# A change to a kernel

A Trainium2 kernel in raw Bass. Each change is traced through the code before it is run; then its result is given, and at the end why.

## The inputs

From the reference program:

~~~python
D_MODEL = 2048
BATCH = 1
SEQ = 256
DEPTH = 1
N_MIXERS = 2
GM_WIDTH = D_MODEL
GM_GROUPS = 8
GM_GROUP_DIM = GM_WIDTH // GM_GROUPS
GM_CHUNK = 128
NSA_HEAD_DIM = 128
NSA_HEADS = D_MODEL // NSA_HEAD_DIM
NSA_KV_HEADS = 4
NSA_GQA = NSA_HEADS // NSA_KV_HEADS
CMP_LEN = 32
CMP_STRIDE = 16
SEL_BLK = 64
SEL_TOPN = 16
SEL_LOCAL = 2
WINDOW = 512
Q_BLK = 128
FORCE = 1.0e4
NSA_Q_DIM = NSA_HEADS * NSA_HEAD_DIM
NSA_KV_DIM = NSA_KV_HEADS * NSA_HEAD_DIM
NSA_IN_DIM = NSA_Q_DIM + 6 * NSA_KV_DIM + 3 * NSA_HEADS
N_GROUPS = 4
EXP_PER_GROUP = 8
N_EXPERTS = N_GROUPS * EXP_PER_GROUP
TOP_K = 2
D_EXPERT = 512
MOE_BLK = 256
EPS = 1e-6
NEG = -1e30
kernel_name = "hybrid_gmlp_nsa_hmoe"
_drawn_inputs = setup_inputs
def setup_inputs(seed: int = 0) -> dict:
    key = jax.random.key(seed)
    keys = list(jax.random.split(key, 32))
    def nrm(shape, scale):
        return jax.random.normal(keys.pop(), shape, jnp.float32) * scale
    n_a = (DEPTH + N_MIXERS - 1) // N_MIXERS
    n_b = DEPTH // N_MIXERS
    Dh = NSA_HEAD_DIM
    return {
        "x": nrm((BATCH, SEQ, D_MODEL), 1.0),
        "norm_mix": 1.0 + nrm((DEPTH, D_MODEL), 0.02),
        "norm_ffn": 1.0 + nrm((DEPTH, D_MODEL), 0.02),
        "norm_final": 1.0 + nrm((D_MODEL,), 0.02),
        "a_w_in": nrm((n_a, D_MODEL, 2 * GM_WIDTH), D_MODEL ** -0.5),
        "a_ln_g": 1.0 + nrm((n_a, GM_WIDTH), 0.02),
        "a_ln_b": nrm((n_a, GM_WIDTH), 0.02),
        "a_w_s": nrm((n_a, GM_GROUPS, GM_CHUNK, GM_CHUNK), GM_CHUNK ** -0.5),
        "a_b_s": 1.0 + nrm((n_a, GM_GROUPS, GM_CHUNK), 0.02),
        "a_w_out": nrm((n_a, GM_WIDTH, D_MODEL), GM_WIDTH ** -0.5),
        "b_w_in": nrm((n_b, D_MODEL, NSA_IN_DIM), D_MODEL ** -0.5),
        "b_ck_pe": nrm((n_b, CMP_LEN, Dh), 0.1),
        "b_ck_w1": nrm((n_b, CMP_LEN * Dh, Dh), (CMP_LEN * Dh) ** -0.5),
        "b_ck_w2": nrm((n_b, Dh, Dh), Dh ** -0.5),
        "b_cv_pe": nrm((n_b, CMP_LEN, Dh), 0.1),
        "b_cv_w1": nrm((n_b, CMP_LEN * Dh, Dh), (CMP_LEN * Dh) ** -0.5),
        "b_cv_w2": nrm((n_b, Dh, Dh), Dh ** -0.5),
        "b_w_out": nrm((n_b, NSA_Q_DIM, D_MODEL), NSA_Q_DIM ** -0.5),
        "r_w_group": nrm((DEPTH, D_MODEL, N_GROUPS), D_MODEL ** -0.5),
        "r_b_group": nrm((DEPTH, N_GROUPS), 0.01),
        "r_w_exp": nrm((DEPTH, D_MODEL, N_EXPERTS), D_MODEL ** -0.5),
        "r_b_exp": nrm((DEPTH, N_EXPERTS), 0.01),
        "e_w_gate": nrm((DEPTH, N_EXPERTS, D_MODEL, D_EXPERT), D_MODEL ** -0.5),
        "e_w_up": nrm((DEPTH, N_EXPERTS, D_MODEL, D_EXPERT), D_MODEL ** -0.5),
        "e_w_down": nrm((DEPTH, N_EXPERTS, D_EXPERT, D_MODEL), D_EXPERT ** -0.5),
    }
def setup_inputs(seed=0):
    import zlib
    import numpy as np
    out = dict(_drawn_inputs(seed))
    spreads = {}
    factors = {'norm_final': 7.455,
     'a_ln_g': 20.812,
     'a_ln_b': 18.211,
     'a_b_s': 10.853,
     'r_b_group': 20.909,
     'r_b_exp': 16.46,
     'norm_ffn': 6.285}
    for name, (base, spread) in spreads.items():
        noise = np.random.default_rng([zlib.crc32(name.encode()), seed]).standard_normal(out[name].shape)
        drawn = base * np.exp(spread * noise) if base else spread * noise
        out[name] = jnp.asarray(drawn.astype(out[name].dtype))
    for name, factor in factors.items():
        out[name] = (out[name] * factor).astype(out[name].dtype)
    return out
~~~

## The kernel

This version passes the check below. Parts that the changes do not touch are left out, as marked.

~~~python
from contextlib import ExitStack
import concourse.bass as bass
from concourse import mybir
F32 = mybir.dt.float32
F32R = mybir.dt.float32r
I32 = mybir.dt.int32
BF16 = mybir.dt.bfloat16
ALU = mybir.AluOpType
ACT = mybir.ActivationFunctionType
AX_X = mybir.AxisListType.X
P = 128
EPS = 1e-6
CAP = 32
BIG = 1.0e30
def hybrid_layer(nc, x, norm_mix, norm_ffn, norm_final, w_in, ln_g, ln_b, w_s, b_s, w_out,
                 r_w_group, r_b_group, r_w_exp, r_b_exp, e_gate, e_up, e_down, out):
    _, T, D = x.shape
    NT = T // P
    KD = D // P
    NBLK = 512
    NB = D // NBLK
    GRP = w_s.shape[1]
    GD = D // GRP
    NGRP = r_w_group.shape[2]
    NEXP = r_w_exp.shape[2]
    EPG = NEXP // NGRP
    NR = NGRP + NEXP
    FE = e_gate.shape[3]
    FT = FE // P
    NC = 12
    KC = 4
    HC = 8
    NQ = P // CAP
    MAXP = T // CAP
    assert (NT, KD, NB, FT, NQ, GD, NGRP * EPG) == (2, 16, 4, 4, 4, 256, NEXP)
    with ExitStack() as ctx:
        def sem(name):
            return ctx.enter_context(nc.semaphore(name))
        def sb(name, shape, dt=F32, stack=ctx):
            return stack.enter_context(nc.sbuf_tensor(name, shape, dt))
        ring = sb("ring", [P, NC, 2048])
        h = sb("h", [P, NT, D])
        v = sb("v", [P, NT, D])
        ident = sb("ident", [P, P])
        iota_cap = sb("iota_cap", [P, CAP])
        before = sb("before", [P, P], BF16)
        ones_bf = sb("ones_bf", [P, P], BF16)
        ones = sb("ones", [P, P])
        w_router = sb("w_router", [P, KD, NR])
# ... lines 50 to 67 left out
        rstd_x, rms_x, ssq_x, rstd_v, std_v = (rows[:, i, :] for i in range(5))
        rstd_h, rms_h, ssq_h, rstd_o, rms_o, ssq_o = (rows[:, i, :] for i in range(5, 11))
        with ExitStack() as mixer:
            xT_hi = sb("xT_hi", [P, KD, T], F32R, mixer)
            xT_lo = sb("xT_lo", [P, KD, T], F32R, mixer)
            w_raw = sb("w_raw", [P, 4, 2, NBLK], F32, mixer)
            w_hi = sb("w_hi", [P, 2, 2, NBLK], F32R, mixer)
            w_lo = sb("w_lo", [P, 2, 2, NBLK], F32R, mixer)
            u = sb("u", [P, 2, NT, NBLK], F32, mixer)
        acc = sb("acc", [P, NT, D])
        g_final = sb("g_final", [P, D])
        xe = sb("xe", [P, NBLK])
        xeT = sb("xeT", [P, KC, NQ, CAP])
        gu = sb("gu", [P, 256])
        silu_g = sb("silu_g", [P, 2, 2 * CAP])
        hT = sb("hT", [P, 2, 2 * CAP])
        y = sb("y", [P, D])
        scatT = sb("scatT", [P, NT, P])
        y_x = sb("y_x", [CAP, D])
        scatT_x = sb("scatT_x", [CAP, NT, P])
        scat = sb("scat", [P, NT, P])
        scat_x = sb("scat_x", [P, NT, CAP])
        sel = sb("sel", [P, NT, CAP])
        iota_pass = sb("iota_pass", [P, CAP])
        lg = sb("lg", [P, NT, NR])
        rt = sb("rt", [P, 12, NT, NEXP])
        rc = sb("rc", [P, 8, NT])
        rx = sb("rx", [P, 4, NEXP])
        ws_raw = ring[:, 9, 0:GRP * P].rearrange("p (g s) -> p g s", g=GRP)
        ws_T = ring[:, 9, GRP * P:2 * GRP * P].rearrange("p (g s) -> p g s", g=GRP)
        g_ln, b_ln = ring[:, 10, :], ring[:, 11, :]
        h_T = v[:, :, :].rearrange("p a (b t) -> p (a b) t", t=T)
        bank = [ctx.enter_context(nc.psum_tensor(f"bank{i}", [P, NBLK], F32)) for i in range(8)]
        Z = [[bank[0], bank[1]], [bank[2], bank[3]]]
        X = bank[4:8]
        L = bank[6:8]
        R = bank[4]
        COUNTS = slice(128, 128 + NEXP)
        O = bank[0:4]
        XE, GU, TR, Y = bank[4], bank[5], bank[6], bank[7]
        x_in = [sem(f"x_in{q}") for q in range(NB)]
        raw_in = [sem(f"raw_in{s}") for s in range(4)]
        chunk_in = [sem(f"chunk_in{c}") for c in range(NC)]
        cols_in, cols_ps, cols_done = sem("cols_in"), sem("cols_ps"), sem("cols_done")
        ws_in, router_in, ln_in, final_in = sem("ws_in"), sem("router_in"), sem("ln_in"), sem("final_in")
        consts, ws_masked = sem("consts"), sem("ws_masked")
        xt_ps, xt_hi, xt_lo = sem("xt_ps"), sem("xt_hi"), sem("xt_lo")
        hi_done, lo_done, w_used = sem("hi_done"), sem("lo_done"), sem("w_used")
        v_ready, u_ready, y_done = sem("v_ready"), sem("u_ready"), sem("y_done")
        ln_step, ln_done, var_done, std_done = sem("ln_step"), sem("ln_done"), sem("var_done"), sem("std_done")
        wst_ps, wst_done = sem("wst_ps"), sem("wst_done")
        sv_ps, sv_done = sem("sv_ps"), sem("sv_done")
        yt_ps, yt_hi, yt_lo = sem("yt_ps"), sem("yt_hi"), sem("yt_lo")
        sumsq_x_done, rms_x_done, rstd_x_done = sem("sumsq_x_done"), sem("rms_x_done"), sem("rstd_x_done")
        h_done, sumsq_h_done = sem("h_done"), sem("sumsq_h_done")
        ht_ps, ht_act, ht_dve = sem("ht_ps"), sem("ht_act"), sem("ht_dve")
        router_w_ready, count_f_ready = sem("router_w_ready"), sem("count_f_ready")
        ssq_h_done, rms_h_done = sem("ssq_h_done"), sem("rms_h_done")
# ... lines 126 to 131 left out
        chunk_used, no_more_passes = sem("chunk_used"), sem("no_more_passes")
        out_ready_act, acc_g_done = sem("out_ready_act"), sem("acc_g_done")
        ssq_o_done, ssq_o_sum, rms_o_done, rstd_o_done, out_ready, out_stored = (
            sem("ssq_o_done"), sem("ssq_o_sum"), sem("rms_o_done"), sem("rstd_o_done"), sem("out_ready"), sem("out_stored"))
        class PassSems:
            def __init__(self, s):
# ... lines 138 to 152 left out
                self.o_free = sem(f"o_free{s}")
        first, extra = PassSems(""), PassSems("_x")
        def adds_done(n_scatters):
            return n_scatters * NT * NB + NB
        def w_in_half(col, hc):
            return w_in[0, hc * 2 * P:(hc + 1) * 2 * P, bass.ds(col, NBLK)].rearrange("(j p) n -> p j n", p=P)
        def w_out_half(col, hc):
            return w_out[0, hc * 2 * P:(hc + 1) * 2 * P, col:col + NBLK].rearrange("(j p) n -> p j n", p=P)
        def expert_chunk(e, c):
            if c < 8:
                w, k = (e_gate, e_up)[c % 2], c // 2
                return w[0, e, k * KC * P:(k + 1) * KC * P, :].rearrange("(j p) n -> p j n", p=P)
            return e_down[0, e, (c - 8) * P:(c - 7) * P, :]
        def ring_slot(c):
            return ring[:, c, :].rearrange("p (j n) -> p j n", j=KC) if c < 8 else ring[:, c, :]
        def experts(eng, run_pass, scatter, after_extra, at_start=None, before_extra=None):
            with eng.Fori(0, NEXP // NQ) as g:
                for q in range(NQ):
                    e = NQ * g + q
                    count = eng.value_load(count_i[0:1, bass.ds(e, 1)], min_val=0, max_val=T)
                    if at_start is not None:
                        with eng.If(count <= CAP):
                            at_start()
                        with eng.Else():
                            eng.nop()
                    run_pass(first, e, q, e, g)
                    with eng.If(count > CAP):
                        eng.wait_ge(extra_ready, 1)
                        eng.wait_ge(first.y, e + 1)
                        eng.wait_ge(first.o_free, NT * NB * g + NB)
                        n_extra = eng.value_load(extra_i[0:1, bass.ds(e, 1)], min_val=1, max_val=MAXP - 1)
                        n_before = eng.value_load(extra_before_i[0:1, bass.ds(e, 1)], min_val=0,
                                                  max_val=T * 2 // CAP)
                        if before_extra is not None:
                            before_extra()
                        with eng.Fori(0, n_extra) as i:
                            run_pass(extra, n_before + i, 0, e, None)
                            scatter(extra, n_before + i)
                        eng.wait_ge(extra.o_free, adds_done(n_before + n_extra))
                        after_extra()
                    with eng.Else():
                        eng.nop()
                scatter(first, g)
        block = ctx.enter_context(nc.Block())
        @block.sync
        def _(sp):
            def load_half(src, n, hc, fresh=False):
                if not fresh:
                    sp.wait_ge(lo_done, HC * n + hc - 3)
                sp.dma_start(w_raw[:, hc % 4, :, :], src).then_inc(raw_in[hc % 4], 16)
            def load_first_expert(c):
                sp.dma_start(ring_slot(c), expert_chunk(0, c)).then_inc(chunk_in[c], 16)
            for q in range(NB):
                cols = slice(q * NBLK, (q + 1) * NBLK)
                sp.dma_start(h[:, :, cols], x[0, :, cols].rearrange("(t p) d -> p t d", p=P)).then_inc(x_in[q], 16)
                load_half(w_in_half(D, q), 0, q, fresh=True)
            for n in range(2 * NB):
                col = D + n * NBLK if n < NB else (n - NB) * NBLK
                for hc in range(4 if n == 0 else 0, HC):
                    load_half(w_in_half(col, hc), n, hc)
                load_first_expert(n)
            for n in range(NB):
                for hc in range(HC):
                    load_half(w_out_half(n * NBLK, hc), 2 * NB + n, hc)
                c = 2 * NB + n
                if c == 9:
                    sp.wait_ge(sv_ps, NT * GRP // 2)
                if c == 10:
                    sp.wait_ge(ln_done, NT * NB)
                load_first_expert(c)
            sp.wait_ge(w_used, 3 * NB * HC)
            sp.dma_start(g_final[:, :], norm_final.rearrange("(a d) -> a d", a=1).partition_broadcast(P)
                         ).then_inc(final_in, 16)
            with sp.Fori(1, NEXP) as e:
                for c in range(NC):
                    if c == 0:
                        sp.wait_ge(no_more_passes, e)
                    if c in (6, 7):
                        sp.wait_ge(first.gu_ps, e)
                    elif c == NC - 1:
                        sp.wait_ge(first.y_ps, e)
                    else:
                        sp.wait_ge(chunk_used, (NC - 3) * (e - 1) + (c // 2 * 2 + 2 if c < 6 else c - 1))
                    sp.dma_start(ring_slot(c), expert_chunk(e, c)).then_inc(chunk_in[c], 16)
            for t in range(NT):
                for j in range(2):
                    sp.wait_ge((out_ready, out_ready_act)[j], t + 1)
                    cols = slice(j * D // 2, (j + 1) * D // 2)
                    sp.dma_start(out[0, t * P:(t + 1) * P, cols], acc[:, t, cols]).then_inc(out_stored, 16)
            sp.wait_ge(out_stored, 16 * NT * 2)
        @block.gpsimd
        def _(pool):
            pool.memset(ones[:, :], 1.0).then_inc(p_step, 1)
# ... lines 246 to 249 left out
            pool.dma_start(ws_raw, w_s[0].rearrange("g t s -> t g s")).then_inc(ws_in, 16)
            pool.dma_start(w_router[:, :, 0:NGRP], r_w_group[0].rearrange("(k p) n -> p k n", p=P)).then_inc(router_in, 16)
            pool.dma_start(w_router[:, :, NGRP:NR], r_w_exp[0].rearrange("(k p) n -> p k n", p=P)).then_inc(router_in, 16)
            pool.dma_start(b_router[:, 0:NGRP], r_b_group.partition_broadcast(P)).then_inc(router_in, 16)
            pool.dma_start(b_router[:, NGRP:NR], r_b_exp.partition_broadcast(P)).then_inc(router_in, 16)
            pool.dma_start(g_ln, ln_g.partition_broadcast(P)).then_inc(ln_in, 16)
            pool.dma_start(b_ln, ln_b.partition_broadcast(P)).then_inc(ln_in, 16)
            pool.affine_select(out=before[:, :], in_=ones[:, :], compare_op=ALU.is_gt, fill=0.0, base=0,
                               pattern=[[1, P]], channel_multiplier=-1).then_inc(consts, 1)
            pool.memset(ones_bf[:, :], 1.0).then_inc(consts, 1)
            pool.iota(iota_cap[:, :], pattern=[[1, CAP]], base=0, channel_multiplier=0,
                      allow_small_or_imprecise_dtypes=True).then_inc(consts, 1)
            pool.iota(iota_e[:, :, :], pattern=[[0, NT], [1, NEXP]], base=0, channel_multiplier=0,
                      allow_small_or_imprecise_dtypes=True).then_inc(consts, 1)
            pool.wait_ge(router_in, 16 * 4)
            pool.wait_ge(cols_done, 1)
# ... lines 266 to 268 left out
            pool.affine_select(out=ws_raw, in_=ws_raw, compare_op=ALU.is_ge, fill=0.0, base=0,
                               pattern=[[0, GRP], [-1, P]], channel_multiplier=1).then_inc(ws_masked, 1)
            pool.wait_ge(w_used, 3 * NB * HC)
            pool.wait_ge(h_done, NB * NT)
            for t in range(NT):
                pool.tensor_copy(acc[:, t, :], h[:, t, :]).then_inc(acc_init, 1)
            steps = [1]
            def then_step(ins):
                ins.then_inc(p_step, 1)
                steps[0] += 1
                pool.wait_ge(p_step, steps[0])
# ... lines 280 to 295 left out
        IDENT_READY, ALL_CONSTS = 2, 6
        @block.scalar
        def _(act):
            act.dma_start(col_rows[0:KD, :], norm_mix.rearrange("a (k p) -> (a k) p", p=P)).then_inc(cols_in, 16)
            act.dma_start(col_rows[KD:2 * KD, :], norm_ffn.rearrange("a (k p) -> (a k) p", p=P)).then_inc(cols_in, 16)
            act.dma_start(col_rows[2 * KD:2 * KD + GRP, :], b_s[0]).then_inc(cols_in, 16)
            act.wait_ge(cols_ps, 1)
            act.copy(cols_T[:, :], Z[0][0][:, 0:2 * KD + GRP]).then_inc(cols_done, 1)
            act.wait_ge(cols_done, 1)
            def hi_half(n, hc, fresh=False):
                if not fresh:
                    act.wait_ge(w_used, HC * n + hc - 1)
                act.wait_ge(raw_in[hc % 4], 16 * (2 * n + hc // 4 + 1))
                act.copy(w_hi[:, hc % 2, :, :], w_raw[:, hc % 4, :, :]).then_inc(hi_done, 1)
            def gelu_block(n, parity, dst, done):
                act.wait_ge(w_used, HC * (n + 1))
                for t in range(NT):
                    act.activation(dst(t), Z[parity][t][:, :], ACT.Gelu_apprx_tanh,
                                   scale=rstd_x[:, t:t + 1]).then_inc(done, 1)
            def square_x(t):
                act.activation(v[:, t, :], h[:, t, :], ACT.Square, accum_out=ssq_x[:, t:t + 1]).then_inc(sumsq_x_done, 1)
            for hc in range(HC):
                for k in (2 * hc, 2 * hc + 1):
# ... lines 319 to 355 left out
            def bias_v(i):
                g, t = i // NT * 2, i % NT
                act.wait_ge(sv_ps, i + 1)
                for j in range(2):
                    r = act.activation(v[:, t, (g + j) * GD:(g + j + 1) * GD], X[i % 4][:, j * GD:(j + 1) * GD],
                                       ACT.Identity, bias=bias_s[:, g + j:g + j + 1])
                r.then_inc(sv_done, 1)
# ... lines 363 to 372 left out
            def yT_hi(i):
                act.wait_ge(w_used, HC * (2 * NB - 1) + i + 1)
                act.wait_ge(yt_ps, i + 1)
                act.copy(xT_hi[:, 2 * i:2 * i + 2, :], X[i % 4][:, :].rearrange("p (k t) -> p k t", k=2)
                         ).then_inc(yt_hi, 1)
# ... lines 378 to 385 left out
            for hc in range(2, HC):
                hi_half(n, hc)
                if hc == 2:
                    act.activation(rows[:, 11, 0:1], eps_col[:, :], ACT.Sqrt)
                if hc in (3, 4):
                    yT_hi(HC - 2 + hc - 3)
            def sumsq_block(b):
                for t in range(NT):
                    act.wait_ge(h_done, NT * b + t + 1)
                    act.activation(u[:, 1, t, :], h[:, t, b * NBLK:(b + 1) * NBLK], ACT.Square,
                                   accum_out=sumsq_h[:, t, b:b + 1]).then_inc(sumsq_h_done, 1)
            def hT_first(b):
                act.wait_ge(ht_ps, 2 * b + 1)
                act.copy(h_T[:, 4 * b:4 * b + 2, :], X[0][:, :].rearrange("p (k t) -> p k t", k=2)).then_inc(ht_act, 1)
            for b in range(NB - 1):
                n = 2 * NB + 1 + b
                for hc in range(HC):
                    hi_half(n, hc)
                    if hc == 2:
                        sumsq_block(b)
                    if hc == 5:
                        hT_first(b)
            sumsq_block(NB - 1)
            hT_first(NB - 1)
            act.wait_ge(ssq_h_done, 1)
            act.activation(rms_h, ssq_h, ACT.Sqrt, scale=1.0 / D, bias=eps_col[:, :]).then_inc(rms_h_done, 1)
            act.activation(rows[:, 11, 0:1], eps_col[:, :], ACT.Exp)
            for i in range(2):
                act.wait_ge(exp_in, i + 1)
                src = (rt[:, 1, :, 0:NGRP], rc[:, 4, :])[i]
                act.activation((rt[:, 2, :, 0:NGRP], rc[:, 5, :])[i], src, ACT.Exp).then_inc(exp_done, 1)
            def run_pass(s, n, q, e, g):
                act.activation(rows[:, 11, 0:1], eps_col[:, :], ACT.Silu)
                act.wait_ge(s.xe_ps, n + 1)
                act.copy(xe[:, :], XE[:, :]).then_inc(s.xe, 1)
                act.wait_ge(s.gu_ps, n + 1)
                act.copy(gu[:, :], GU[:, 0:256]).then_inc(s.gu, 1)
                act.wait_ge(s.tr_ps, n + 1)
                act.activation(silu_g[:, :, :], TR[:, 0:256].rearrange("p (b c) -> p b c", b=2)[:, :, 0:2 * CAP],
                               ACT.Silu).then_inc(s.silu, 1)
                act.wait_ge(s.y_ps, n + 1)
                dst = y[q * CAP:(q + 1) * CAP, :] if s is first else y_x[:, :]
                for j in range(NB):
                    ins = act.copy(dst[:, j * NBLK:(j + 1) * NBLK], Y[j * CAP:(j + 1) * CAP, :])
                ins.then_inc(s.y, 1)
            def scatter(s, m):
                act.wait_ge(s.scat_ps, m + 1)
                if s is first:
                    act.copy(scatT[:, :, :], XE[:, 0:NT * P].rearrange("p (a t) -> p a t", a=NT)).then_inc(s.scatT, 1)
                else:
                    act.copy(scatT_x[:, :, :], XE[0:CAP, 0:NT * P].rearrange("p (a t) -> p a t", a=NT)
                             ).then_inc(s.scatT, 1)
            act.wait_ge(counts_ready, 1)
            experts(act, run_pass, scatter, after_extra=lambda: act.sem_inc(extras_over, 1))
            for t in range(NT):
                for j in range(NB):
                    act.wait_ge(first.o_free, adds_done(NEXP // NQ - 1) + NB * t + j + 1)
                    act.activation(ring[:, t, j * NBLK:(j + 1) * NBLK], acc[:, t, j * NBLK:(j + 1) * NBLK], ACT.Square,
                                   accum_out=sumsq_o[:, t, j:j + 1]).then_inc(ssq_o_done, 1)
                if t == 0:
                    act.activation(rows[:, 11, 0:1], eps_col[:, :], ACT.Sqrt)
            for t in range(NT):
                act.wait_ge(ssq_o_sum, t + 1)
                act.activation(rms_o[:, t:t + 1], ssq_o[:, t:t + 1], ACT.Sqrt, scale=1.0 / D,
                               bias=eps_col[:, :]).then_inc(rms_o_done, 1)
                act.wait_ge(rstd_o_done, t + 1)
                act.activation(acc[:, t, D // 2:D], h[:, t, D // 2:D], ACT.Copy, scale=rstd_o[:, t:t + 1]
                               ).then_inc(out_ready_act, 1)
        @block.vector
        def _(dve):
# ... lines 456 to 458 left out
            def lo_half(n, hc):
                dve.wait_ge(hi_done, HC * n + hc + 1)
                dve.tensor_tensor(w_lo[:, hc % 2, :, :], w_raw[:, hc % 4, :, :],
                                  w_hi[:, hc % 2, :, :].bitcast(F32), ALU.subtract).then_inc(lo_done, 1)
# ... lines 463 to 491 left out
            def norm_v(t, b):
                cols = slice(b * NBLK, (b + 1) * NBLK)
                dve.scalar_tensor_tensor(out=v[:, t, cols], in0=v[:, t, cols], scalar=v_mean_var[:, t, 0:1],
                                         in1=g_ln[:, cols], op0=ALU.subtract, op1=ALU.mult).then_inc(ln_step, 1)
                dve.wait_ge(ln_step, NT * NB + 2 + NB * t + b)
                dve.scalar_tensor_tensor(out=v[:, t, cols], in0=v[:, t, cols], scalar=rstd_v[:, t:t + 1],
                                         in1=b_ln[:, cols], op0=ALU.mult, op1=ALU.add).then_inc(ln_done, 1)
# ... lines 499 to 503 left out
            def gate_v(b):
                for t in range(NT):
                    dve.wait_ge(u_ready, NT * b + t + 1)
                    dve.wait_ge(sv_done, NT * (b + 1))
                    cols = slice(b * NBLK, (b + 1) * NBLK)
                    dve.tensor_tensor(v[:, t, cols], u[:, b % 2, t, :], v[:, t, cols], ALU.mult).then_inc(y_done, 1)
# ... lines 510 to 514 left out
            def yT_lo(i):
                dve.wait_ge(yt_hi, i + 1)
                dve.tensor_tensor(xT_lo[:, 2 * i:2 * i + 2, :], X[i % 4][:, :].rearrange("p (k t) -> p k t", k=2),
                                  xT_hi[:, 2 * i:2 * i + 2, :].bitcast(F32), ALU.subtract).then_inc(yt_lo, 1)
# ... lines 519 to 525 left out
            n = 2 * NB
            for hc in range(HC):
                lo_half(n, hc)
                if hc == 1:
                    gate_v(3)
                if hc in (3, 4):
                    yT_lo(HC - 2 + hc - 3)
            def hT_second(b):
                dve.wait_ge(ht_ps, 2 * b + 2)
                dve.tensor_copy(h_T[:, 4 * b + 2:4 * b + 4, :], X[1][:, :].rearrange("p (k t) -> p k t", k=2)
                                ).then_inc(ht_dve, 1)
            def add_x(b):
                dve.wait_ge(w_used, HC * (2 * NB + b + 1))
                for t in range(NT):
                    cols = slice(b * NBLK, (b + 1) * NBLK)
                    dve.tensor_tensor(h[:, t, cols], Z[b % 2][t][:, :], h[:, t, cols], ALU.add).then_inc(h_done, 1)
            for b in range(NB - 1):
                n = 2 * NB + 1 + b
                for hc in range(HC):
# ... lines 545 to 555 left out
            def then_step(ins):
                ins.then_inc(r_step, 1)
                steps[0] += 1
                dve.wait_ge(r_step, steps[0])
            def bc(ap, n):
                return ap.unsqueeze(2).to_broadcast([P, NT, n])
            def first_of(onehot, values, best, n, scratch):
                then_step(dve.tensor_tensor(scratch, values, bc(best, n), ALU.is_equal))
                then_step(dve.scalar_tensor_tensor(out=scratch, in0=scratch, scalar=-1000.0, in1=iota_e[:, :, 0:n],
                                                   op0=ALU.mult, op1=ALU.add))
                then_step(dve.tensor_reduce(rc[:, 7, :], scratch, AX_X, ALU.min))
                then_step(dve.tensor_tensor(onehot, scratch, bc(rc[:, 7, :], n), ALU.is_equal))
# ... lines 568 to 579 left out
            then_step(dve.tensor_reduce(g_max, lg_g, AX_X, ALU.max))
            dve.tensor_tensor(rt[:, 1, :, 0:NGRP], lg_g, bc(g_max, NGRP), ALU.subtract).then_inc(exp_in, 1)
            group_hot = rt[:, 0, :, 0:NGRP]
            first_of(group_hot, lg_g, g_max, NGRP, rt[:, 3, :, 0:NGRP])
# ... lines 584 to 615 left out
            dve.wait_ge(count_f_ready, 1)
            def run_pass(s, n, q, e, g):
                iota = iota_cap
                if s is extra:
                    iota = iota_pass
                    dve.tensor_scalar(iota_pass[:, :], iota_pass[:, :], float(CAP), None, ALU.add
                                      ).then_inc(iota_moved, 1)
                    dve.wait_ge(iota_moved, n + 1)
                for t in range(NT):
                    rank = rank_of[:, t, bass.ds(e, 1)]
                    dve.tensor_scalar(sel[:, t, :], iota[:, :], rank, rstd_h[:, t:t + 1], ALU.is_equal, ALU.mult)
                    dst = scat[:, t, q * CAP:(q + 1) * CAP] if s is first else scat_x[:, t, :]
                    ins = dve.tensor_scalar(dst, iota[:, :], rank, weight_of[:, t, bass.ds(e, 1)],
                                            ALU.is_equal, ALU.mult)
                ins.then_inc(s.sel, 1)
                dve.wait_ge(s.xeT_ps, n + 1)
                dve.tensor_tensor(xeT[:, :, :, :], TR[:, :].rearrange("p (b j c) -> p b j c", b=KC, j=NQ),
                                  g_ffn.rearrange("p (j b) -> p b j", b=KC).unsqueeze(3).to_broadcast([P, KC, NQ, CAP]),
                                  ALU.mult).then_inc(s.xeT, 1)
                dve.wait_ge(s.silu, n + 1)
                dve.tensor_tensor(hT[:, :, :], silu_g[:, :, :],
                                  TR[:, 0:256].rearrange("p (b c) -> p b c", b=2)[:, :, 2 * CAP:4 * CAP],
                                  ALU.mult).then_inc(s.hT, 1)
            def scatter(s, m):
                for t in range(NT):
                    for j in range(NB):
                        dve.wait_ge(s.scattered, NT * NB * m + NB * t + j + 1)
                        cols = slice(j * NBLK, (j + 1) * NBLK)
                        dve.tensor_tensor(acc[:, t, cols], O[j][:, :], acc[:, t, cols], ALU.add).then_inc(s.o_free, 1)
            dve.wait_ge(acc_init, NT)
            def first_ranks():
                dve.tensor_copy(iota_pass[:, :], iota_cap[:, :])
                dve.drain()
            experts(dve, run_pass, scatter, after_extra=lambda: dve.sem_inc(extras_over, 1),
                    before_extra=first_ranks)
            dve.wait_ge(final_in, 16)
            dve.wait_ge(first.xe_ps, NEXP)
            for t in range(NT):
                for j in range(NB):
                    cols = slice(j * NBLK, (j + 1) * NBLK)
                    dve.wait_ge(first.o_free, adds_done(NEXP // NQ - 1) + NB * t + j + 1)
                    dve.tensor_tensor(h[:, t, cols], acc[:, t, cols], g_final[:, cols], ALU.mult).then_inc(acc_g_done, 1)
            for t in range(NT):
                dve.wait_ge(ssq_o_done, NB * (t + 1))
# ... lines 660 to 667 left out
        def _(pe):
# ... lines 669 to 672 left out
            def transpose_x(k):
                pe.wait_ge(x_in[k * P // NBLK], 16)
                if k >= 4:
                    pe.wait_ge(xt_lo, k - 3)
                for t in range(NT):
                    ins = pe.transpose(X[k % 4][:, t * P:(t + 1) * P], h[:, t, k * P:(k + 1) * P], ident[:, :])
                ins.then_inc(xt_ps, 1)
            def column_block(n, parity, ready=None, midway=None):
                for hc in range(HC):
                    pe.wait_ge(lo_done, HC * n + hc + 1)
                    for j in range(2):
# ... lines 684 to 686 left out
                        for t in range(NT):
                            toks = slice(t * P, (t + 1) * P)
                            for part, (a, b) in enumerate(((xT_hi, w_hi), (xT_hi, w_lo), (xT_lo, w_hi))):
                                ins = pe.matmul(Z[parity][t][:, :], a[:, k, toks], b[:, hc % 2, j, :],
                                                start=(k == 0 and part == 0), stop=(k == KD - 1 and part == 2))
                    ins.then_inc(w_used, 1)
                    if midway is not None:
                        midway(hc)
# ... lines 695 to 697 left out
            def next_x(hc):
                for k in (2 * hc + 4, 2 * hc + 5):
                    if k < KD:
                        transpose_x(k)
            column_block(0, 0, lambda k: pe.wait_ge(xt_lo, k + 1), next_x)
            column_block(1, 1)
            pe.wait_ge(ws_masked, 1)
            pe.wait_ge(xt_lo, KD)
            for i in range(GRP // 2):
                for j in range(2):
# ... lines 708 to 713 left out
            def mix_v(i):
                g, t = i // NT * 2, i % NT
                if i == 0:
                    pe.wait_ge(wst_done, GRP // 2)
                    pe.wait_ge(ln_done, NT * NB)
                if i >= 4:
                    pe.wait_ge(sv_done, i - 3)
                for j in range(2):
                    ins = pe.matmul(X[i % 4][:, j * GD:(j + 1) * GD], ws_T[:, g + j, :],
                                    v[:, t, (g + j) * GD:(g + j + 1) * GD], start=True, stop=True)
                ins.then_inc(sv_ps, 1)
            pe.wait_ge(u_ready, NT)
            column_block(NB + 2, 0, midway=mix_v)
            def transpose_y(i):
                pe.wait_ge(y_done, NT * (i // 2 + 1))
                if i < 4:
                    pe.wait_ge(sv_done, NT * GRP // 2)
                else:
                    pe.wait_ge(yt_lo, i - 3)
                for j in range(2):
                    for t in range(NT):
                        ins = pe.transpose(X[i % 4][:, j * T + t * P:j * T + (t + 1) * P],
                                           v[:, t, (2 * i + j) * P:(2 * i + j + 1) * P], ident[:, :])
                ins.then_inc(yt_ps, 1)
            pe.wait_ge(u_ready, 2 * NT)
            column_block(NB + 3, 1, midway=lambda hc: transpose_y(hc) if hc < HC - 2 else None)
            def transpose_h(b):
                pe.wait_ge(h_done, NT * (b + 1))
                pe.wait_ge(yt_lo, KD // 2)
                if b:
                    pe.wait_ge(ht_act, b)
                    pe.wait_ge(ht_dve, b)
                for i in range(2):
# ... lines 747 to 750 left out
                                               h[:, t, k * P:(k + 1) * P], ident[:, :])
                    ins.then_inc(ht_ps, 1)
            def logits(b):
                if b == 0:
                    pe.wait_ge(router_w_ready, 1)
                pe.wait_ge(ht_act, b + 1)
                pe.wait_ge(ht_dve, b + 1)
                for t in range(NT):
                    for k in range(4 * b, 4 * b + 4):
                        ins = pe.matmul(L[t][:, 0:NR], h_T[:, k, t * P:(t + 1) * P], w_router[:, k, :],
                                        start=(k == 0), stop=(k == KD - 1))
                    if b == NB - 1:
                        ins.then_inc(logits_ps, 1)
            for b in range(NB):
                def midway(hc):
                    if b == 0 and hc in (1, 2):
                        transpose_y(HC - 2 + hc - 1)
                    if b and hc == 3:
                        transpose_h(b - 1)
                    if b and hc == 6:
                        logits(b - 1)
                if b < 2:
                    pe.wait_ge(u_ready, NT * (b + 3))
                else:
                    pe.wait_ge(h_done, NT * (b - 1))
                column_block(2 * NB + b, b % 2, (lambda k: pe.wait_ge(yt_lo, k // 2 + 1)) if b == 0 else None, midway)
            transpose_h(NB - 1)
            logits(NB - 1)
# ... lines 779 to 783 left out
            pe.matmul(R[:, COUNTS], ones_bf[:, :], mask[:, 0, :], start=True, stop=False)
            pe.matmul(R[:, COUNTS], ones_bf[:, :], mask[:, 1, :], start=False, stop=True).then_inc(ranks_ps, 1)
            def run_pass(s, n, q, e, g):
                is_first = s is first
                pe.wait_ge(s.sel, n + 1)
                for t in range(NT):
                    for j in range(NB):
                        ins = pe.matmul(XE[j * CAP:(j + 1) * CAP, :], sel[:, t, :],
                                        h[:, t, j * NBLK:(j + 1) * NBLK], start=(t == 0), stop=(t == NT - 1))
                ins.then_inc(s.xe_ps, 1)
                pe.wait_ge(s.xe, n + 1)
                for b in range(KC):
                    ins = pe.transpose(TR[:, b * P:(b + 1) * P], xe[:, b * P:(b + 1) * P], ident[:, :])
                ins.then_inc(s.xeT_ps, 1)
                pe.wait_ge(s.xeT, n + 1)
                for kc in range(FT):
                    if is_first:
                        pe.wait_ge(chunk_in[2 * kc], 16 * (n + 1))
                        pe.wait_ge(chunk_in[2 * kc + 1], 16 * (n + 1))
                    for kk in range(KC):
                        for c in range(NQ):
                            half = kk * FE + (c % 2) * 256
                            ins = pe.matmul(GU[c * CAP:(c + 1) * CAP, 0:256], xeT[:, kk, kc, :],
                                            ring[:, 2 * kc + c // 2, half:half + 256],
                                            start=(kc == 0 and kk == 0), stop=(kc == FT - 1 and kk == KC - 1))
                    if is_first and kc < FT - 1:
                        ins.then_inc(chunk_used, 2)
                ins.then_inc(s.gu_ps, 1)
                if is_first and q == NQ - 1:
                    transpose_scat(first)
                pe.wait_ge(s.gu, n + 1)
                for b in range(2):
                    ins = pe.transpose(TR[:, b * P:(b + 1) * P], gu[:, b * P:(b + 1) * P], ident[:, :])
                ins.then_inc(s.tr_ps, 1)
                pe.wait_ge(s.hT, n + 1)
                for f in range(FT):
                    if is_first:
                        pe.wait_ge(chunk_in[8 + f], 16 * (n + 1))
                    for j in range(NB):
                        ins = pe.matmul(Y[j * CAP:(j + 1) * CAP, :], hT[:, f % 2, (f // 2) * CAP:(f // 2 + 1) * CAP],
                                        ring[:, 8 + f, j * NBLK:(j + 1) * NBLK], start=(f == 0), stop=(f == FT - 1))
                    if is_first and f < FT - 1:
                        ins.then_inc(chunk_used, 1)
                ins.then_inc(s.y_ps, 1)
                if not is_first:
                    transpose_scat(extra)
            def transpose_scat(s):
                for t in range(NT):
                    if s is first:
                        ins = pe.transpose(XE[:, t * P:(t + 1) * P], scat[:, t, :], ident[:, :])
                    else:
                        ins = pe.transpose(XE[0:CAP, t * P:(t + 1) * P], scat_x[:, t, :], ident[:, :])
                ins.then_inc(s.scat_ps, 1)
            def scatter(s, m):
                a, b = (scatT, y) if s is first else (scatT_x, y_x)
                pe.wait_ge(s.scatT, m + 1)
                pe.wait_ge(s.y, NQ * (m + 1) if s is first else m + 1)
                for t in range(NT):
                    for j in range(NB):
                        pe.wait_ge(s.o_free, NT * NB * m + NB * t + j + 1)
                        pe.matmul(O[j][:, :], a[:, t, :], b[:, j * NBLK:(j + 1) * NBLK],
                                  start=True, stop=True).then_inc(s.scattered, 1)
            pe.wait_ge(counts_ready, 1)
            experts(pe, run_pass, scatter, at_start=lambda: pe.sem_inc(no_more_passes, 1),
                    after_extra=lambda: pe.sem_inc(no_more_passes, 1))
_INS = ["x", "norm_mix", "norm_ffn", "norm_final", "a_w_in", "a_ln_g", "a_ln_b", "a_w_s", "a_b_s", "a_w_out",
        "r_w_group", "r_b_group", "r_w_exp", "r_b_exp", "e_w_gate", "e_w_up", "e_w_down"]
def kernel(**inputs):
# ... lines 852 to 856 left out
    for name in _INS:
        a = _np.ascontiguousarray(inputs[name])
        arrays[f"in_{name}"] = a
        args.append(nc.dram_tensor(f"in_{name}", a.shape, mybir.dt.from_np(a.dtype), kind="ExternalInput").ap())
    out = nc.dram_tensor("out_h", inputs["x"].shape, F32, kind="ExternalOutput").ap()
# ... lines 862 to 865 left out
~~~

## The check

Each version is built for the chip and then run in the instruction-level simulator with its race detector on. The run must end, and the outputs must be finite and agree with the reference within bounds. A version can fail by a data race, a semaphore race, a deadlock, NaN or inf, wrong values, a read of memory that it has not written, or a refusal by the build. The simulator fills memory that was never written with NaN and refuses most reads of bytes that still belong to an earlier tile.

## Change 1, to the kernel above

~~~diff
--- before.py
+++ after.py
@@ -29,6 +29,7 @@
     FT = FE // P
     NC = 12
     KC = 4
+    NDBL = 6
     HC = 8
     NQ = P // CAP
     MAXP = T // CAP
@@ -74,29 +75,32 @@
             w_hi = sb("w_hi", [P, 2, 2, NBLK], F32R, mixer)
             w_lo = sb("w_lo", [P, 2, 2, NBLK], F32R, mixer)
             u = sb("u", [P, 2, NT, NBLK], F32, mixer)
+            h_T = u[:, 0, :, :].rearrange("p a (b t) -> p (a b) t", t=T)
+            square = u[:, 1, :, :]
         acc = sb("acc", [P, NT, D])
-        g_final = sb("g_final", [P, D])
-        xe = sb("xe", [P, NBLK])
+        late = sb("late", [P, 4, 2048])
+        y = sb("y", [P, D])
         xeT = sb("xeT", [P, KC, NQ, CAP])
         gu = sb("gu", [P, 256])
         silu_g = sb("silu_g", [P, 2, 2 * CAP])
         hT = sb("hT", [P, 2, 2 * CAP])
-        y = sb("y", [P, D])
         scatT = sb("scatT", [P, NT, P])
-        y_x = sb("y_x", [CAP, D])
         scatT_x = sb("scatT_x", [CAP, NT, P])
         scat = sb("scat", [P, NT, P])
         scat_x = sb("scat_x", [P, NT, CAP])
         sel = sb("sel", [P, NT, CAP])
         iota_pass = sb("iota_pass", [P, CAP])
-        lg = sb("lg", [P, NT, NR])
-        rt = sb("rt", [P, 12, NT, NEXP])
-        rc = sb("rc", [P, 8, NT])
-        rx = sb("rx", [P, 4, NEXP])
+        with ExitStack() as router:
+            lg = sb("lg", [P, NT, NR], F32, router)
+            rt = sb("rt", [P, 12, NT, NEXP], F32, router)
+            rc = sb("rc", [P, 8, NT], F32, router)
+            rx = sb("rx", [P, 4, NEXP], F32, router)
+        y_x = sb("y_x", [CAP, D])
+        xe = w_router[:, :, :].rearrange("p k n -> p (k n)")[:, 0:NBLK]
+        g_final = ring[:, 0, :]
         ws_raw = ring[:, 9, 0:GRP * P].rearrange("p (g s) -> p g s", g=GRP)
         ws_T = ring[:, 9, GRP * P:2 * GRP * P].rearrange("p (g s) -> p g s", g=GRP)
         g_ln, b_ln = ring[:, 10, :], ring[:, 11, :]
-        h_T = v[:, :, :].rearrange("p a (b t) -> p (a b) t", t=T)
         bank = [ctx.enter_context(nc.psum_tensor(f"bank{i}", [P, NBLK], F32)) for i in range(8)]
         Z = [[bank[0], bank[1]], [bank[2], bank[3]]]
         X = bank[4:8]
@@ -108,6 +112,7 @@
         x_in = [sem(f"x_in{q}") for q in range(NB)]
         raw_in = [sem(f"raw_in{s}") for s in range(4)]
         chunk_in = [sem(f"chunk_in{c}") for c in range(NC)]
+        chunk_in_odd = [sem(f"chunk_in_odd{c}") for c in range(NDBL)]
         cols_in, cols_ps, cols_done = sem("cols_in"), sem("cols_ps"), sem("cols_done")
         ws_in, router_in, ln_in, final_in = sem("ws_in"), sem("router_in"), sem("ln_in"), sem("final_in")
         consts, ws_masked = sem("consts"), sem("ws_masked")
@@ -163,8 +168,20 @@
                 w, k = (e_gate, e_up)[c % 2], c // 2
                 return w[0, e, k * KC * P:(k + 1) * KC * P, :].rearrange("(j p) n -> p j n", p=P)
             return e_down[0, e, (c - 8) * P:(c - 7) * P, :]
-        def ring_slot(c):
-            return ring[:, c, :].rearrange("p (j n) -> p j n", j=KC) if c < 8 else ring[:, c, :]
+        def slot_of(c, odd):
+            if odd and c < NDBL:
+                return v[:, c, :] if c < NT else late[:, c - NT, :]
+            return ring[:, c, :]
+        def load_chunk(sp, e, c, odd):
+            dst = slot_of(c, odd)
+            if c < 8:
+                dst = dst.rearrange("p (j n) -> p j n", j=KC)
+            sp.dma_start(dst, expert_chunk(e, c)).then_inc((chunk_in_odd if odd and c < NDBL else chunk_in)[c], 16)
+        def wait_chunk(pe, c, g, q):
+            if c >= NDBL:
+                pe.wait_ge(chunk_in[c], 16 * (NQ * g + q + 1))
+            else:
+                pe.wait_ge((chunk_in, chunk_in_odd)[q % 2][c], 16 * (NQ // 2 * g + q // 2 + 1))
         def experts(eng, run_pass, scatter, after_extra, at_start=None, before_extra=None):
             with eng.Fori(0, NEXP // NQ) as g:
                 for q in range(NQ):
@@ -186,7 +203,7 @@
                         if before_extra is not None:
                             before_extra()
                         with eng.Fori(0, n_extra) as i:
-                            run_pass(extra, n_before + i, 0, e, None)
+                            run_pass(extra, n_before + i, q, e, g)
                             scatter(extra, n_before + i)
                         eng.wait_ge(extra.o_free, adds_done(n_before + n_extra))
                         after_extra()
@@ -200,8 +217,6 @@
                 if not fresh:
                     sp.wait_ge(lo_done, HC * n + hc - 3)
                 sp.dma_start(w_raw[:, hc % 4, :, :], src).then_inc(raw_in[hc % 4], 16)
-            def load_first_expert(c):
-                sp.dma_start(ring_slot(c), expert_chunk(0, c)).then_inc(chunk_in[c], 16)
             for q in range(NB):
                 cols = slice(q * NBLK, (q + 1) * NBLK)
                 sp.dma_start(h[:, :, cols], x[0, :, cols].rearrange("(t p) d -> p t d", p=P)).then_inc(x_in[q], 16)
@@ -210,7 +225,7 @@
                 col = D + n * NBLK if n < NB else (n - NB) * NBLK
                 for hc in range(4 if n == 0 else 0, HC):
                     load_half(w_in_half(col, hc), n, hc)
-                load_first_expert(n)
+                load_chunk(sp, 0, n, False)
             for n in range(NB):
                 for hc in range(HC):
                     load_half(w_out_half(n * NBLK, hc), 2 * NB + n, hc)
@@ -219,21 +234,35 @@
                     sp.wait_ge(sv_ps, NT * GRP // 2)
                 if c == 10:
                     sp.wait_ge(ln_done, NT * NB)
-                load_first_expert(c)
-            sp.wait_ge(w_used, 3 * NB * HC)
-            sp.dma_start(g_final[:, :], norm_final.rearrange("(a d) -> a d", a=1).partition_broadcast(P)
-                         ).then_inc(final_in, 16)
-            with sp.Fori(1, NEXP) as e:
-                for c in range(NC):
+                load_chunk(sp, 0, c, False)
+                if n in (1, 2):
+                    if n == 1:
+                        sp.wait_ge(yt_ps, KD // 2)
+                    load_chunk(sp, 1, n - 1, True)
+            def load_expert(e, odd):
+                is_1 = isinstance(e, int)
+                for c in range(NT if is_1 else 0, NC):
                     if c == 0:
+                        sp.wait_ge(no_more_passes, e - 1)
+                    if c == NDBL:
                         sp.wait_ge(no_more_passes, e)
-                    if c in (6, 7):
+                    if c < NDBL:
+                        if not is_1:
+                            sp.wait_ge(chunk_used, (NC - 3) * (e - 2) + c // 2 * 2 + 2)
+                    elif c < 8:
                         sp.wait_ge(first.gu_ps, e)
                     elif c == NC - 1:
                         sp.wait_ge(first.y_ps, e)
                     else:
-                        sp.wait_ge(chunk_used, (NC - 3) * (e - 1) + (c // 2 * 2 + 2 if c < 6 else c - 1))
-                    sp.dma_start(ring_slot(c), expert_chunk(e, c)).then_inc(chunk_in[c], 16)
+                        sp.wait_ge(chunk_used, (NC - 3) * (e - 1) + c - 1)
+                    load_chunk(sp, e, c, odd)
+            sp.wait_ge(w_used, 3 * NB * HC)
+            load_expert(1, True)
+            with sp.Fori(1, NEXP // 2) as m:
+                load_expert(2 * m, False)
+                load_expert(2 * m + 1, True)
+            sp.dma_start(g_final, norm_final.rearrange("(a d) -> a d", a=1).partition_broadcast(P)
+                         ).then_inc(final_in, 16)
             for t in range(NT):
                 for j in range(2):
                     sp.wait_ge((out_ready, out_ready_act)[j], t + 1)
@@ -392,11 +421,11 @@
             def sumsq_block(b):
                 for t in range(NT):
                     act.wait_ge(h_done, NT * b + t + 1)
-                    act.activation(u[:, 1, t, :], h[:, t, b * NBLK:(b + 1) * NBLK], ACT.Square,
+                    act.activation(square[:, t, :], h[:, t, b * NBLK:(b + 1) * NBLK], ACT.Square,
                                    accum_out=sumsq_h[:, t, b:b + 1]).then_inc(sumsq_h_done, 1)
             def hT_first(b):
                 act.wait_ge(ht_ps, 2 * b + 1)
-                act.copy(h_T[:, 4 * b:4 * b + 2, :], X[0][:, :].rearrange("p (k t) -> p k t", k=2)).then_inc(ht_act, 1)
+                act.copy(h_T[:, 0:2, :], X[0][:, :].rearrange("p (k t) -> p k t", k=2)).then_inc(ht_act, 1)
             for b in range(NB - 1):
                 n = 2 * NB + 1 + b
                 for hc in range(HC):
@@ -417,7 +446,7 @@
             def run_pass(s, n, q, e, g):
                 act.activation(rows[:, 11, 0:1], eps_col[:, :], ACT.Silu)
                 act.wait_ge(s.xe_ps, n + 1)
-                act.copy(xe[:, :], XE[:, :]).then_inc(s.xe, 1)
+                act.copy(xe, XE[:, :]).then_inc(s.xe, 1)
                 act.wait_ge(s.gu_ps, n + 1)
                 act.copy(gu[:, :], GU[:, 0:256]).then_inc(s.gu, 1)
                 act.wait_ge(s.tr_ps, n + 1)
@@ -532,7 +561,7 @@
                     yT_lo(HC - 2 + hc - 3)
             def hT_second(b):
                 dve.wait_ge(ht_ps, 2 * b + 2)
-                dve.tensor_copy(h_T[:, 4 * b + 2:4 * b + 4, :], X[1][:, :].rearrange("p (k t) -> p k t", k=2)
+                dve.tensor_copy(h_T[:, 2:4, :], X[1][:, :].rearrange("p (k t) -> p k t", k=2)
                                 ).then_inc(ht_dve, 1)
             def add_x(b):
                 dve.wait_ge(w_used, HC * (2 * NB + b + 1))
@@ -757,7 +786,7 @@
                 pe.wait_ge(ht_dve, b + 1)
                 for t in range(NT):
                     for k in range(4 * b, 4 * b + 4):
-                        ins = pe.matmul(L[t][:, 0:NR], h_T[:, k, t * P:(t + 1) * P], w_router[:, k, :],
+                        ins = pe.matmul(L[t][:, 0:NR], h_T[:, k - 4 * b, t * P:(t + 1) * P], w_router[:, k, :],
                                         start=(k == 0), stop=(k == KD - 1))
                     if b == NB - 1:
                         ins.then_inc(logits_ps, 1)
@@ -798,13 +827,13 @@
                 pe.wait_ge(s.xeT, n + 1)
                 for kc in range(FT):
                     if is_first:
-                        pe.wait_ge(chunk_in[2 * kc], 16 * (n + 1))
-                        pe.wait_ge(chunk_in[2 * kc + 1], 16 * (n + 1))
+                        wait_chunk(pe, 2 * kc, g, q)
+                        wait_chunk(pe, 2 * kc + 1, g, q)
                     for kk in range(KC):
                         for c in range(NQ):
                             half = kk * FE + (c % 2) * 256
                             ins = pe.matmul(GU[c * CAP:(c + 1) * CAP, 0:256], xeT[:, kk, kc, :],
-                                            ring[:, 2 * kc + c // 2, half:half + 256],
+                                            slot_of(2 * kc + c // 2, q % 2)[:, half:half + 256],
                                             start=(kc == 0 and kk == 0), stop=(kc == FT - 1 and kk == KC - 1))
                     if is_first and kc < FT - 1:
                         ins.then_inc(chunk_used, 2)
@@ -818,7 +847,7 @@
                 pe.wait_ge(s.hT, n + 1)
                 for f in range(FT):
                     if is_first:
-                        pe.wait_ge(chunk_in[8 + f], 16 * (n + 1))
+                        wait_chunk(pe, 8 + f, g, q)
                     for j in range(NB):
                         ins = pe.matmul(Y[j * CAP:(j + 1) * CAP, :], hT[:, f % 2, (f // 2) * CAP:(f // 2 + 1) * CAP],
                                         ring[:, 8 + f, j * NBLK:(j + 1) * NBLK], start=(f == 0), stop=(f == FT - 1))
~~~

### Trace

1. Hunks in order.
 a. `NDBL = 6` is a new constant.
 b. `h_T = u[:, 0, ...]` and `square = u[:, 1, ...]` become views of `u`. `late` [P,4,2048] is new. `lg`, `rt`, `rc`, `rx` move into a stack that closes before `y_x` is allocated. `xe` becomes a view of `w_router`, and `g_final` becomes `ring[:, 0, :]`.
 c. There are six semaphores `chunk_in_odd`.
 d. `slot_of`, `load_chunk` and `wait_chunk` put odd experts' chunks 0-1 in `v` and 2-5 in `late`.
 e. The extra pass is called with `q, e, g`.
 f. SP loads expert 1's chunks 0-1 into `v` after `yt_ps`, then runs `load_expert`. The `g_final` DMA moves to the end.
 g. ACT and DVE use the smaller `h_T`, and `square`.
 h. PE uses the smaller `h_T`, `wait_chunk` and `slot_of`.

2. Space, in bytes per partition. The mixer holds xT_hi 16384, xT_lo 16384, w_raw 16384, w_hi 8192, w_lo 8192 and u 8192, which is 73728. The later set: acc 16384, late to 49152, y to 57344, xeT to 59392, gu to 60416, silu_g and hT to 61440, scatT, scatT_x and scat to 64512, scat_x and sel to 65024, iota_pass to 65152. The router set ends at 69088, and `y_x` runs 65152..73344. That is below 73728, so the peak does not grow.

3. Does the router overlay clash with `h_T` (65536..69632)? `lg` is 65152..65440, clear of it. `rt` starts at 65440 and does overlap. In the printed lines `rt` is written from the group logits, after `logits_ps`, which the last PE logits matmuls increment; the lines between are left out. `square` is 69632..73728, above `rx`. `y_x` is written by ACT only in extra passes, behind `extra_ready` and DVE's `s.sel`, which follow DVE's router work. The declarations of `rank_of` and `weight_of` are left out, so whether they live in `rt` is not guessed at.

4. `h_T` now holds one block. `hT_first(b)` waits `ht_ps >= 2*b+1`. PE runs `transpose_h(b-1)` at hc 3 and `logits(b-1)` at hc 6, and the next transposes come after. The Trainium skill's TensorE page states that matmuls start and complete in program order, so `ht_ps` 3 implies logits(0) has finished reading. For k=4..7, b=1, the index is 0..3, and [P,2,512] regroups to [P,4,256]. The previous content, `u[:, 0]`, was read by `gate_v(2)`, upstream of `transpose_y` and so of `h_done`. Ordered.

5. `v` as an expert slot: SP at n=1 waits `yt_ps` for KD//2 = 8, all eight `transpose_y`. Transposes 6 and 7 run in block 8 at hc 1 and 2, and SP has by then issued block 9's halves, so no cycle arises. `h_T` no longer sits in `v`, and no printed later reader of `v` remains apart from PE's odd slots. Chunks 0 and 1 go out at n=1 and n=2, and `load_expert(1, True)` starts at c=NT=2.

6. `late` covers xT_lo and w_raw. `load_expert(1)` comes after `w_used` 96, so the last matmuls have run; they follow `lo_done`, which follows ACT's and DVE's reads of `w_raw`. Closed.

7. Reuse of the double slots. For e=2, c=0 waits `no_more_passes >= 1` (expert 0's extras) and `chunk_used >= 2`; c=5 waits 6. For e=17, c=4 waits 9*15+6 = 141, expert 15's third pair. For e=31, c=0 waits `no_more_passes >= 30`, and c=6 waits 31 and `gu_ps >= 31`. Each is the preceding reader of that slot. PE's count: expert 5 is g=1, q=1, waiting `chunk_in_odd` 16*(2+0+1) = 48, the third odd expert (1, 3, 5). Expert 31: 16*(14+1+1) = 256, sixteen odd loads. Each semaphore has one DMA in flight, because a reload waits for a use that itself waited on the previous load. SP stays no more than one expert ahead, and its waits are on earlier passes. No deadlock appears.

8. The extra pass now passes q, so `slot_of(..., q % 2)` picks the right parity, and the loads of e+2 wait for `no_more_passes`. On ACT and DVE `q` is used only where `s is first`, and on PE under `is_first` and in `slot_of(..., q % 2)`. Benign.

9. `xe`: `w_router` has 16*36 = 576 columns, of which 512 are used. ACT writes it after `xe_ps`, downstream of the last logits. In order.

10. `g_final = ring[:, 0, :]`: who else touches slot 0 at the end? The DMA follows `load_expert(31)`, whose c=11 waits `first.y_ps >= 31`, and c=6 waited for expert 30's extras. Expert 30 is the last even expert, and expert 31 reads chunk 0 from `v`. So the DMA is safe against PE.

11. ACT's closing loop, untouched by the diff, is `act.activation(ring[:, t, j * NBLK:(j + 1) * NBLK], acc[...], ACT.Square, ...)`. For t=0, j=0..3 it writes squares into `ring[:, 0, 0:2048]`, exactly `g_final`. Formerly `g_final` had its own buffer, and ring slots 0 and 1 were free scratch by then. Is anything ordering this write? ACT waits only `first.o_free >= adds_done(7) + NB*t + j + 1`. That semaphore is incremented by DVE's scatter, which precedes `dve.wait_ge(final_in, 16)`. ACT never waits `final_in` or `acc_g_done` in these lines. So the DMA write and ACT's write of the same bytes are unordered.

12. The reader: DVE waits `final_in`, then the same `o_free` value, and reads `g_final[:, cols]` for t=0 and t=1. At t=0, j=0 ACT writes columns 0..511 of slot 0 while DVE reads columns 0..511 of slot 0, each released by the same increment. At t=1 DVE rereads all four column blocks, which ACT's t=0 writes would have replaced with squares. The architecture page of the Trainium skill says engines run in parallel and are ordered only by semaphores. Nothing orders the pair, on any schedule, and every run reaches this tail. The lines left out after `ssq_o_done` come later and cannot order these accesses.

13. Weighing. The slot parity, `v`, `late` and `h_T` overlays close. The aliasing of `g_final` with ACT's scratch `ring[:, 0]` does not close: write against read (ACT, DVE) and write against write (ACT, DMA). Wrong values would also follow, but the race detector should report the unordered accesses first. The forecast is a data race at the final norm.

Verdict before the run: it fails with a data race (chance of passing: 4 in 100).

### Result

The version failed with a data race.

~~~text
RaceCondition: Single-core race (core 0)
WRITE(ring) without proper synchronization with prior op WRITE(ring) that updates final_in to 16, but this WRITE only waited on final_in >= 0. The prior op is SDMA packets on HWDGE queue of SP (qSPDynamicHW) engines 0,1,2,3,4,5,6,7,8,9,10,11,12,13,14,15 (#484 on engine 0).
Prior Instruction I-408 :  SP DMACopy out=[dt.float32@ring_set:[[24576, 128], [1, 2048]]] in=[dt.float32@in_norm_final_set:[[0, 128], [1, 2048]]] queue=qSPDynamicHW mode=Copy oob_is_err=True cce_op=AluOpType.bypass single_packet=False ant_dge_precooked=True  update:S[final_in]+=16
Current Instruction I-1387 : ACT Activation wait:S[o_free]>=61 out=[dt.float32@ring_set:[[24576, 128], [1, 512]], dt.float32@sumsq_o_set:[[8, 128], [1, 1]]] in=[dt.float32@acc_set:[[4096, 128], [1, 512]], 0, 1, 0] func=ActivationFunctionType.Square  update:S[ssq_o_done]++1
~~~

## Trying a fix

Step 11 found it: I-408 is the `g_final` DMA raising `final_in`, and I-1387 is ACT's first closing `Square`, waiting `o_free` >= 61. The scratch must leave slot 0. Slots 1 and 2 are free by then, whereas a wait would leave step 12's overwrite.

~~~diff
--- before.py
+++ after.py
@@ -470,5 +470,5 @@
                 for j in range(NB):
                     act.wait_ge(first.o_free, adds_done(NEXP // NQ - 1) + NB * t + j + 1)
-                    act.activation(ring[:, t, j * NBLK:(j + 1) * NBLK], acc[:, t, j * NBLK:(j + 1) * NBLK], ACT.Square,
+                    act.activation(ring[:, t + 1, j * NBLK:(j + 1) * NBLK], acc[:, t, j * NBLK:(j + 1) * NBLK], ACT.Square,
                                    accum_out=sumsq_o[:, t, j:j + 1]).then_inc(ssq_o_done, 1)
                 if t == 0:
~~~

Squares go to `ring` slots 1 and 2, last read in expert 30's passes; expert 31 takes those chunks from `v` and `late`, and `o_free` 61 follows PE's last scatter group. Slot 0 then has only the DMA and DVE, joined by `final_in`. No space or count changes. The remaining risk is `y_x` over the router tiles, if the left-out `rank_of` or `weight_of` lives there. Chance of passing: 86 in 100.

The patched version passed the check.

The run confirms that scratch in slots 1 and 2 clears the race; the patched version was not run on a chip. It cures the fault and gives up nothing. "a wait would leave step 12's overwrite" is true of `final_in`; waiting for all eight `acc_g_done` would prevent it. "`o_free` 61 follows PE's last scatter group" is false: it follows that group's first matmul. That is enough here, because PE issues that matmul after expert 31's last pass. The `y_x` risk was a guess at left-out lines.

## Why change 1 failed

The deciding rule comes from the code and the message: when a DMA and an engine, or two engines, access the same bytes and at least one of them writes, a wait, an explicit drain or a chain of them must put the later access after the earlier one has completed. This holds for two writes, and for a write and a read. Before the change `g_final` had its own buffer, and ACT's scratch met only ring slots whose readers had finished.

A chip could give wrong values. The Trainium skill's architecture page calls unsynced concurrent access a real hazard, and squares left in slot 0 when DVE reads it would be multiplied into the output as the norm weight. Chip: not run.

The trace in hindsight. The trace's forecast was right, and step 11 decided it. Step 12's DVE pair is likely real but is not the one the message names; the patched version has neither.

Step 5, "SP has by then issued block 9's halves", is false. Half 7 of block 9 waits `lo_done >= 76`, which needs `w_used >= 74`, so it follows transposes 6 and 7. There is still no cycle.

Step 12, "each released by the same increment", is false. Both wait for `o_free` 61, but DVE's multiply also stands behind all eight adds of the last scatter in its own program order, and behind its waits for `final_in` and `first.xe_ps`.

Step 3 rests partly on left-out lines. The patched version keeps the overlays and passes, which settles them for the check only.

To carry over. When a buffer is re-homed as a view of a ring slot, list every remaining writer of that slot, including scratch outputs in untouched loops at the kernel's tail, and find the wait that orders each against the new load and its readers.
